# A deeper ring of raw gate/up weight tiles in the SwiGLU job loop, used by the expert phase: loads, splits and their semaphore counts

A Trainium2 kernel in raw Bass, reviewed for correctness before it was run.

## The reference

~~~python
import math
import jax, jax.numpy as jnp
from jax import lax
import numpy as np
D_MODEL = 1024
BATCH = 1
SEQ = 1024
DEPTH = 2
POOL_WINDOWS = (2, 4, 8, 16)
N_POOL_GROUPS = 4
POOL_GROUP = D_MODEL // N_POOL_GROUPS
HEAD_DIM = 64
N_HEADS = D_MODEL // HEAD_DIM
N_KV_HEADS = 4
GROUP_SIZE = N_HEADS // N_KV_HEADS
N_BRANCH = 3
CMP_LEN = 32
CMP_STRIDE = 16
CMP_HIDDEN = 4 * HEAD_DIM
SLC_LEN = 64
N_SEL = 4
WINDOW = 256
Q_BLOCK = 128
FORCED_SCORE = 1.0e4
N_BUCKETS = 32
MAX_DISTANCE = 128
D_FF = (7 * D_MODEL) // 2
N_EXPERTS = 8
TOP_K = 2
EPS = 1e-6
NEG = -1e30
TINY = 1e-30
kernel_name = "yoco_pool_nsa_moe_hybrid"
def rmsnorm(x, g):
    xf = x.astype(jnp.float32)
    y = xf * lax.rsqrt(jnp.mean(xf * xf, axis=-1, keepdims=True) + EPS)
    return (y * g.astype(jnp.float32)).astype(x.dtype)
def masked_softmax(s, mask):
    s = jnp.where(mask, s, NEG)
    m = jnp.max(s, axis=-1, keepdims=True)
    p = jnp.where(mask, jnp.exp(s - m), 0.0)
    return p / jnp.maximum(jnp.sum(p, axis=-1, keepdims=True), TINY)
def rel_bucket(dist):
    n = jnp.maximum(dist, 0)
    max_exact = N_BUCKETS // 2
    nf = jnp.maximum(n, 1).astype(jnp.float32)
    large = max_exact + (jnp.log(nf / max_exact) / math.log(MAX_DISTANCE / max_exact)
                         * (N_BUCKETS - max_exact)).astype(jnp.int32)
    large = jnp.minimum(large, N_BUCKETS - 1)
    return jnp.where(n < max_exact, n, large)
def pool_mixer(h, w_grp, scale):
    B, S, D = h.shape
    hg = h.reshape(B, S, N_POOL_GROUPS, POOL_GROUP)
    csum = jnp.cumsum(hg.astype(jnp.float32), axis=1)
    t = jnp.arange(S)
    pooled = []
    for gi, w in enumerate(POOL_WINDOWS):
        c = csum[:, :, gi]
        prev = jnp.pad(c, ((0, 0), (w, 0), (0, 0)))[:, :S]
        cnt = jnp.minimum(t + 1, w).astype(jnp.float32)[None, :, None]
        pooled.append((c - prev) / cnt)
    pooled = jnp.stack(pooled, axis=2)
    diff = (pooled - hg.astype(jnp.float32)).astype(h.dtype)
    y = jnp.einsum('bsgc,gcd->bsgd', diff, w_grp).reshape(B, S, D)
    return y * scale
def swiglu(h, wg, wu, wd):
    return (jax.nn.silu(h @ wg) * (h @ wu)) @ wd
def moe(h, router, wg, wu, wd):
    B, S, D = h.shape
    xf = h.reshape(-1, D)
    logits = jnp.einsum('nd,de->ne', xf, router, preferred_element_type=jnp.float32)
    top_val, top_idx = lax.top_k(logits, TOP_K)
    gate = jax.nn.softmax(top_val, axis=-1)
    flat_e = top_idx.reshape(-1)
    order = jnp.argsort(flat_e)
    tok = order // TOP_K
    sizes = jnp.bincount(flat_e, length=N_EXPERTS).astype(jnp.int32)
    xs = xf[tok]
    hid = jax.nn.silu(lax.ragged_dot(xs, wg, sizes)) * lax.ragged_dot(xs, wu, sizes)
    ys = lax.ragged_dot(hid, wd, sizes) * gate.reshape(-1)[order][:, None].astype(h.dtype)
    return jnp.zeros_like(xf).at[tok].add(ys).reshape(B, S, D)
def build_shared_kv(x, norm_kv, w_kv, g_k, cmp_pos, cmp_w1, cmp_w2):
    B, S, _ = x.shape
    y = rmsnorm(x, norm_kv)
    kv = (y @ w_kv).reshape(B, S, 2 * N_BRANCH, N_KV_HEADS, HEAD_DIM)
    k_c, v_c, k_s, v_s, k_w, v_w = [kv[:, :, i] for i in range(2 * N_BRANCH)]
    nc = (S - CMP_LEN) // CMP_STRIDE + 1
    idx = np.arange(nc)[:, None] * CMP_STRIDE + np.arange(CMP_LEN)[None, :]
    def compress(z, pos, w1, w2):
        blocks = z[:, idx] + pos[None, None, :, None, :]
        blocks = blocks.transpose(0, 1, 3, 2, 4).reshape(B, nc, N_KV_HEADS, CMP_LEN * HEAD_DIM)
        return jax.nn.silu(blocks @ w1) @ w2
    k_cmp = rmsnorm(compress(k_c, cmp_pos[0], cmp_w1[0], cmp_w2[0]), g_k[0])
    v_cmp = compress(v_c, cmp_pos[1], cmp_w1[1], cmp_w2[1])
    nsb = S // SLC_LEN
    def to_blocks(z):
        return (z.reshape(B, nsb, SLC_LEN, N_KV_HEADS, HEAD_DIM)
                 .transpose(0, 3, 1, 2, 4).reshape(B, N_KV_HEADS, nsb, SLC_LEN * HEAD_DIM))
    k_slc = to_blocks(rmsnorm(k_s, g_k[1]))
    v_slc = to_blocks(v_s)
    pad = ((0, 0), (WINDOW, 0), (0, 0), (0, 0))
    k_win = jnp.pad(rmsnorm(k_w, g_k[2]), pad)
    v_win = jnp.pad(v_w, pad)
    return (k_cmp, v_cmp, k_slc, v_slc, k_win, v_win)
def nsa_mixer(h, w_qg, g_q, w_o, rel_bias, k_cmp, v_cmp, k_slc, v_slc, k_win, v_win):
    B, S, _ = h.shape
    HD = N_HEADS * HEAD_DIM
    G, R, DH = N_KV_HEADS, GROUP_SIZE, HEAD_DIM
    qg = h @ w_qg
    q = rmsnorm(qg[..., :HD].reshape(B, S, G, R, DH), g_q) * (DH ** -0.5)
    gates = jax.nn.sigmoid(qg[..., HD:].astype(jnp.float32)).reshape(B, S, G, R, N_BRANCH).astype(h.dtype)
    nc = k_cmp.shape[1]
    nsb = S // SLC_LEN
    n_sel = min(N_SEL, nsb)
    cmp_start = np.arange(nc) * CMP_STRIDE
    cmp_end = jnp.asarray(cmp_start + CMP_LEN - 1, dtype=jnp.int32)
    slc_start = np.arange(nsb) * SLC_LEN
    overlap = np.clip(np.minimum(cmp_start[:, None] + CMP_LEN, slc_start[None, :] + SLC_LEN)
                      - np.maximum(cmp_start[:, None], slc_start[None, :]), 0, None) / CMP_LEN
    cmp_to_slc = jnp.asarray(overlap, dtype=jnp.float32)
    bias_tab = rel_bias.astype(jnp.float32).reshape(N_BUCKETS, G, R)
    bias_tab_g = bias_tab.transpose(1, 0, 2)
    g_idx = jnp.arange(G)
    jb = jnp.arange(nsb)
    def block(qb):
        t0 = qb * Q_BLOCK
        tq = t0 + jnp.arange(Q_BLOCK)
        qblk = lax.dynamic_slice_in_dim(q, t0, Q_BLOCK, axis=1)
        gblk = lax.dynamic_slice_in_dim(gates, t0, Q_BLOCK, axis=1)
        dc = tq[:, None] - cmp_end[None, :]
        s = jnp.einsum('bqgrd,bcgd->bgrqc', qblk, k_cmp, preferred_element_type=jnp.float32)
        s = s + bias_tab[rel_bucket(dc)].transpose(2, 3, 0, 1)
        p_cmp = masked_softmax(s, dc >= 0)
        o_cmp = jnp.einsum('bgrqc,bcgd->bqgrd', p_cmp.astype(v_cmp.dtype), v_cmp)
        imp = jnp.einsum('bgrqc,cj->bqgj', p_cmp, cmp_to_slc)
        blk_q = tq // SLC_LEN
        valid = jb[None, :] <= blk_q[:, None]
        forced = (jb[None, :] == 0) | (jb[None, :] == blk_q[:, None]) | (jb[None, :] == blk_q[:, None] - 1)
        score = jnp.where(forced[None, :, None, :], FORCED_SCORE,
                          jnp.where(valid[None, :, None, :], imp, NEG))
        _, sel = lax.top_k(score, n_sel)
        sel_t = sel.transpose(0, 2, 1, 3)
        flat = sel_t.reshape(B, G, Q_BLOCK * n_sel)[..., None]
        ks = jnp.take_along_axis(k_slc, flat, axis=2).reshape(B, G, Q_BLOCK, n_sel, SLC_LEN, DH)
        vs = jnp.take_along_axis(v_slc, flat, axis=2).reshape(B, G, Q_BLOCK, n_sel, SLC_LEN, DH)
        pos = sel_t[..., None] * SLC_LEN + jnp.arange(SLC_LEN)
        ds = tq[None, None, :, None, None] - pos
        bias_s = bias_tab_g[g_idx[None, :, None, None, None], rel_bucket(ds)]
        s = jnp.einsum('bqgrd,bgqnld->bgrqnl', qblk, ks, preferred_element_type=jnp.float32)
        s = (s + bias_s.transpose(0, 1, 5, 2, 3, 4)).reshape(B, G, R, Q_BLOCK, n_sel * SLC_LEN)
        mask_s = (ds >= 0).reshape(B, G, 1, Q_BLOCK, n_sel * SLC_LEN)
        p = masked_softmax(s, mask_s).reshape(B, G, R, Q_BLOCK, n_sel, SLC_LEN)
        o_slc = jnp.einsum('bgrqnl,bgqnld->bqgrd', p.astype(vs.dtype), vs)
        kw = lax.dynamic_slice_in_dim(k_win, t0, Q_BLOCK + WINDOW, axis=1)
        vw = lax.dynamic_slice_in_dim(v_win, t0, Q_BLOCK + WINDOW, axis=1)
        kpos = t0 - WINDOW + jnp.arange(Q_BLOCK + WINDOW)
        dw = tq[:, None] - kpos[None, :]
        mw = (dw >= 0) & (dw < WINDOW) & (kpos[None, :] >= 0)
        s = jnp.einsum('bqgrd,bkgd->bgrqk', qblk, kw, preferred_element_type=jnp.float32)
        s = s + bias_tab[rel_bucket(dw)].transpose(2, 3, 0, 1)
        p = masked_softmax(s, mw)
        o_win = jnp.einsum('bgrqk,bkgd->bqgrd', p.astype(vw.dtype), vw)
        return gblk[..., 0:1] * o_cmp + gblk[..., 1:2] * o_slc + gblk[..., 2:3] * o_win
    out = lax.map(block, jnp.arange(S // Q_BLOCK))
    out = out.transpose(1, 0, 2, 3, 4, 5).reshape(B, S, HD)
    return out @ w_o
def setup_inputs(seed: int = 0) -> dict:
    key = jax.random.key(seed)
    ks = iter(jax.random.split(key, 32))
    f32 = jnp.float32
    def nrm(shape, fan_in):
        return jax.random.normal(next(ks), shape, f32) * (fan_in ** -0.5)
    def gain(shape):
        return 1.0 + 0.05 * jax.random.normal(next(ks), shape, f32)
    n_a = DEPTH // 2
    n_b = DEPTH - n_a
    n_dense = (DEPTH + 1) // 2
    n_moe = DEPTH // 2
    HD = N_HEADS * HEAD_DIM
    return {
        "x": jax.random.normal(next(ks), (BATCH, SEQ, D_MODEL), f32),
        "rel_bias": 0.5 * jax.random.normal(next(ks), (N_BUCKETS, N_HEADS), f32),
        "norm_mix": gain((DEPTH, D_MODEL)),
        "norm_ffn": gain((DEPTH, D_MODEL)),
        "pool_w": nrm((n_a, N_POOL_GROUPS, POOL_GROUP, POOL_GROUP), POOL_GROUP),
        "pool_scale": gain((n_a, D_MODEL)),
        "norm_kv": gain((D_MODEL,)),
        "w_kv": nrm((D_MODEL, 2 * N_BRANCH * N_KV_HEADS * HEAD_DIM), D_MODEL),
        "g_k": gain((N_BRANCH, HEAD_DIM)),
        "cmp_pos": 0.1 * jax.random.normal(next(ks), (2, CMP_LEN, HEAD_DIM), f32),
        "cmp_w1": nrm((2, CMP_LEN * HEAD_DIM, CMP_HIDDEN), CMP_LEN * HEAD_DIM),
        "cmp_w2": nrm((2, CMP_HIDDEN, HEAD_DIM), CMP_HIDDEN),
        "w_qg": nrm((n_b, D_MODEL, HD + N_BRANCH * N_HEADS), D_MODEL),
        "g_q": gain((n_b, HEAD_DIM)),
        "w_o": nrm((n_b, HD, D_MODEL), HD),
        "ffn_wg": nrm((n_dense, D_MODEL, D_FF), D_MODEL),
        "ffn_wu": nrm((n_dense, D_MODEL, D_FF), D_MODEL),
        "ffn_wd": nrm((n_dense, D_FF, D_MODEL), D_FF),
        "router": nrm((n_moe, D_MODEL, N_EXPERTS), D_MODEL),
        "moe_wg": nrm((n_moe, N_EXPERTS, D_MODEL, D_FF), D_MODEL),
        "moe_wu": nrm((n_moe, N_EXPERTS, D_MODEL, D_FF), D_MODEL),
        "moe_wd": nrm((n_moe, N_EXPERTS, D_FF, D_MODEL), D_FF),
    }
def reference(x, rel_bias, norm_mix, norm_ffn, pool_w, pool_scale, norm_kv, w_kv, g_k,
              cmp_pos, cmp_w1, cmp_w2, w_qg, g_q, w_o, ffn_wg, ffn_wu, ffn_wd,
              router, moe_wg, moe_wu, moe_wd):
    n_a = DEPTH // 2
    shared = None
    for layer in range(DEPTH):
        h = rmsnorm(x, norm_mix[layer])
        if layer < n_a:
            x = x + pool_mixer(h, pool_w[layer], pool_scale[layer])
        else:
            j = layer - n_a
            x = x + nsa_mixer(h, w_qg[j], g_q[j], w_o[j], rel_bias, *shared)
        h = rmsnorm(x, norm_ffn[layer])
        i = layer // 2
        if layer % 2 == 0:
            x = x + swiglu(h, ffn_wg[i], ffn_wu[i], ffn_wd[i])
        else:
            x = x + moe(h, router[i], moe_wg[i], moe_wu[i], moe_wd[i])
        if layer == n_a - 1:
            shared = build_shared_kv(x, norm_kv, w_kv, g_k, cmp_pos, cmp_w1, cmp_w2)
    return x
_drawn_inputs = setup_inputs
def setup_inputs(seed=0):
    import zlib
    import numpy as np
    out = dict(_drawn_inputs(seed))
    spreads = {}
    factors = {'norm_kv': 2.702, 'g_k': 4.384, 'g_q': 4.023}
    for name, (base, spread) in spreads.items():
        noise = np.random.default_rng([zlib.crc32(name.encode()), seed]).standard_normal(out[name].shape)
        drawn = base * np.exp(spread * noise) if base else spread * noise
        out[name] = __import__('jax').numpy.asarray(drawn.astype(out[name].dtype))
    for name, factor in factors.items():
        out[name] = (out[name] * factor).astype(out[name].dtype)
    return out
~~~

## The kernel before

This version passed the check below.

Parts that the change does not touch are left out, as marked.

~~~python
import concourse.bass as bass
from concourse import mybir
from contextlib import ExitStack, contextmanager
F32, F32R, I32, U32 = mybir.dt.float32, mybir.dt.float32r, mybir.dt.int32, mybir.dt.uint32
ALU, ACT, AX = mybir.AluOpType, mybir.ActivationFunctionType, mybir.AxisListType
SEQ, TILES, EPS = 1024, 8, 1e-6
N_GRP, GRP = 4, 256
N_EXP = 8
N_HEADS, N_KV, DH = 16, 4, 64
N_BUCKETS = 32
NEG, LOWEST = -1e30, -3.0e38
NEAR, CB = 384, 120
VEC = NEAR + 16 * 128
MAX_JOBS, JOB_COUNT_AT, WIDTH_ENDS_AT, WIDTH_COUNTS_AT = 13, 56, 56, 62
JOB_WIDTHS, LONGEST, RECORD_WORDS = (128, 224, 256, 320, 352, 384), 3, 68
ROUTE_AT, ROUTE_CONSTS = {}, 0
for _name, _len in (("down", N_EXP), ("prior", LONGEST * LONGEST * N_EXP * N_EXP), ("record", MAX_JOBS + 1),
                    ("expert", LONGEST * N_EXP), ("index", LONGEST * N_EXP), ("skip", LONGEST * N_EXP), ("skip_tiles", LONGEST * N_EXP), ("place", 128)):
    ROUTE_AT[_name] = (ROUTE_CONSTS, _len)
    ROUTE_CONSTS += _len
@contextmanager
def phase_semaphores(nc):
    taken = []
    def new(name):
        taken.append(nc.alloc_semaphore(name))
# ... lines 26 to 29 left out
P = 128
D = 1024
KT = D // P
FF = 3584
MT = FF // P
GROUP = 2
NG = MT // GROUP
SLOT_TILES = 32
E_REC = 4
DENSE_W = 512
def swiglu_jobs(nc, name, wgu, wd, jobs, n_jobs, gather, y_rows, ident, widths, ready=None, after=None):
    CAP = -(-max(widths) // P)
    with ExitStack() as ctx:
        new_semaphore = ctx.enter_context(phase_semaphores(nc))
        def sb(n, shape, dt=F32):
            return ctx.enter_context(nc.sbuf_tensor(f"{name}_{n}", shape, dt))
        def sem(n):
            return new_semaphore(f"{name}_{n}")
        if ready:
            stage, gu_raw, s_gu_loaded = ready
        else:
            stage, gu_raw = sb("stage", [P, CAP, D]), [sb(f"gu_raw{s}", [P, 2 * D]) for s in range(2)]
            s_gu_loaded = [sem(f"gu_loaded{s}") for s in range(2)]
        ids = sb("ids", [P, CAP], mybir.dt.uint32)
        gu_hi = [sb(f"gu_hi{s}", [P, 2, KT, P], F32R) for s in range(2)]
        gu_lo = [sb(f"gu_lo{s}", [P, 2, KT, P], F32R) for s in range(2)]
        wd_raw = [sb(f"wd_raw{s}", [P, GROUP, D]) for s in range(2)]
        wd_hi = [sb(f"wd_hi{s}", [P, GROUP, D], F32R) for s in range(2)]
        wd_lo = [sb(f"wd_lo{s}", [P, GROUP, D], F32R) for s in range(2)]
        act_gate = [sb(f"act_gate{s}", [P, CAP * P]) for s in range(2)]
        hid = [sb(f"hid{s}", [P, CAP * P]) for s in range(2)]
        hid_hi = [sb(f"hid_hi{s}", [P, GROUP, CAP * P], F32R) for s in range(2)]
        hid_lo = [sb(f"hid_lo{s}", [P, GROUP, CAP * P], F32R) for s in range(2)]
        ht_hi = sb("ht_hi", [P, KT, CAP * P], F32R)
        ht_lo = sb("ht_lo", [P, KT, CAP * P], F32R)
        yacc = sb("yacc", [P, CAP, D])
        ps = [ctx.enter_context(nc.psum_tensor(f"{name}_ps{b}", [P, 512], F32)) for b in range(8)]
        gate_ps, up_ps, y_ps = ps[0:4:2], ps[1:4:2], ps[4:8]
        s_wd_loaded = [sem(f"wd_loaded{s}") for s in range(2)]
        s_gu_hi, s_gu_lo = sem("gu_hi_done"), sem("gu_lo_done")
        s_wd_hi, s_wd_lo = sem("wd_hi_done"), sem("wd_lo_done")
        s_gate, s_gu = sem("gate_done"), sem("gu_done")
        s_silu, s_hid, s_hhi, s_hlo = sem("silu_done"), sem("hid_done"), sem("hid_hi_done"), sem("hid_lo_done")
        s_yready, s_yadded = sem("y_ready"), sem("y_added")
        s_zeroed, s_stored, s_store_seen = sem("yacc_zeroed"), sem("y_stored"), sem("store_seen")
        s_ids, s_rows, s_hid_zeroed = sem("ids_loaded"), sem("rows_loaded"), sem("hid_zeroed")
        s_hid_tr = sem("hid_turned")
        s_tr, s_tr_hi, s_tr_lo = sem("tr_done"), sem("tr_hi_done"), sem("tr_lo_done")
# ... lines 78 to 96 left out
        def each_width(eng, body):
            if len(widths) == 1:
                with eng.Fori(0, job_count(eng)) as j:
                    body(j, widths[0])
                return
            for c in reversed(range(len(widths))):
                count = eng.value_load(jobs[0:1, WIDTH_COUNTS_AT + c:WIDTH_COUNTS_AT + c + 1], min_val=0, max_val=MAX_JOBS)
                with eng.If(count == 0):
                    eng.nop()
                with eng.Else():
                    end = eng.value_load(jobs[0:1, WIDTH_ENDS_AT + c:WIDTH_ENDS_AT + c + 1], min_val=0, max_val=MAX_JOBS)
                    first = 0
                    if c + 1 < len(widths):
                        first = eng.value_load(jobs[0:1, WIDTH_ENDS_AT + c + 1:WIDTH_ENDS_AT + c + 2], min_val=0, max_val=MAX_JOBS)
                    with eng.Fori(first, end) as j:
                        body(j, widths[c])
                eng.nop()
        @block.sync
        def _(sp):
            def source(j):
                return field(sp, j, 0, 0, wd.shape[0] // FF - 1)
            def load_gate_up(ws, j, n, s):
                sp.wait_ge(s_gu_lo, j * MT + n + 1)
                tile = n if not isinstance(n, int) or n < MT else n - MT
                sp.dma_start(gu_raw[s][:, :], wgu[bass.ds((ws * MT + tile) * P, P), :]).then_inc(s_gu_loaded[s], 16)
            def load_down(ws, j, q, b):
                sp.wait_ge(s_wd_lo, j * NG + q + 1)
                src = wd[bass.ds((ws * NG + q) * GROUP * P, GROUP * P), :]
                sp.dma_start(wd_raw[b][:, :, :], src.rearrange("(a p) d -> p a d", p=P)).then_inc(s_wd_loaded[b], 16)
            if not ready:
                first = source(0)
                for s in range(2):
                    load_gate_up(first, 0, s, s)
            with sp.Fori(0, job_count(sp)) as j:
                ws = source(j)
                with sp.Fori(0, NG // 2 - 1) as it:
                    for b in range(2):
                        load_down(ws, j, it * 2 + b, b)
                        for s in range(2):
                            load_gate_up(ws, j, it * 4 + (2 * b + 2 + s), s)
                load_down(ws, j, NG - 2, 0)
                for s in range(2):
                    load_gate_up(ws, j, MT - 2 + s, s)
                load_down(ws, j, NG - 1, 1)
                following = source(j + 1)
                for s in range(2):
                    load_gate_up(following, j, MT + s, s)
            if after:
                sp.wait_ge(s_stored, 16)
                after(sp)
        @block.gpsimd
        def _(pool):
            def clear():
                for b in range(2):
                    pool.memset(hid_hi[b][:, :, :].bitcast(F32), 0.0).then_inc(s_hid_zeroed, 1)
                    pool.memset(hid_lo[b][:, :, :].bitcast(F32), 0.0).then_inc(s_hid_zeroed, 1)
            def fetch(j):
                base = field(pool, j, 1, 0, y_rows.shape[1] - CAP)
                gather(pool, j, base, stage, ids, s_ids, s_rows)
            if not ready:
                fetch(0)
            clear()
            with pool.Fori(0, job_count(pool)) as j:
                pool.memset(yacc[:, :, :], 0.0).then_inc(s_zeroed, 1)
                pool.wait_ge(s_tr, j * KT + KT)
                fetch(j + 1)
                base = field(pool, j, 1, 0, y_rows.shape[1] - CAP)
                pool.wait_ge(s_yadded, j * 24 * NG + (24 + 24 * NG))
                def store(tiles):
                    pool.dma_start(y_rows[:, bass.ds(base, tiles), :], yacc[:, 0:tiles, :]).then_inc(s_stored, 16)
                per_height(pool, j, store)
                pool.wait_ge(s_stored, j * 16 + 16)
                pool.sem_inc(s_store_seen, 1)
        @block.scalar
        def _(act):
            def tr_hi(j1):
                for k in range(KT):
                    act.wait_ge(s_tr, j1 * KT + (k + 1))
                    act.copy(ht_hi[:, k, :], ps[k % 4][:, 0:CAP * P]).then_inc(s_tr_hi, 1)
            def split(j, n, s):
                act.wait_ge(s_gu_loaded[s], j * (8 * MT) + (n - s) * 8 + 16)
                act.wait_ge(s_gu, j * MT + n + 1)
                act.copy(gu_hi[s][:, :, :, :].rearrange("p a k c -> p (a k c)"), gu_raw[s][:, :]).then_inc(s_gu_hi, 1)
            split(0, 0, 0)
            tr_hi(0)
            split(0, 1, 1)
            act.wait_ge(s_hid_zeroed, 4)
            def one_job(j, W):
                def job(W):
                    def silu(N, s):
                        if W == P:
                            act.wait_ge(s_gu, N + 3)
                        else:
                            act.wait_ge(s_gate, N + 1)
                        act.wait_ge(s_hid, N + 1)
                        act.activation(act_gate[s][:, 0:W], gate_ps[s][:, 0:W], ACT.Silu).then_inc(s_silu, 1)
                    def hidhi(N, Q, s, b):
                        act.wait_ge(s_yready, Q * 24 + 24)
                        if W == P:
                            act.wait_ge(s_hid_tr, N + 1)
                            act.copy(hid_hi[b][:, s, 0:W], up_ps[s][:, 0:W]).then_inc(s_hhi, 1)
                        else:
                            act.wait_ge(s_hid, N + 3)
                            act.copy(hid_hi[b][:, s, 0:W], hid[s][:, 0:W]).then_inc(s_hhi, 1)
                    def wdhi(q, b):
                        Q = j * NG + q
                        act.wait_ge(s_wd_loaded[b], j * (8 * NG) + (q - b) * 8 + 16)
                        act.wait_ge(s_yready, Q * 24 + 24)
                        act.copy(wd_hi[b][:, :, :], wd_raw[b][:, :, :]).then_inc(s_wd_hi, 1)
                    def post_and_split(m, q, s, b, first=False):
                        silu(j * MT + m, s)
                        if W == P and not first:
                            turned(m - 1, q if s else q - 1, 1 - s, b if s else 1 - b)
                        split(j, m + 2, s)
                        if W > P:
                            hidhi(j * MT + m, j * NG + q, s, b)
                    def turned(m, q, s, b):
                        hidhi(j * MT + m, j * NG + q, s, b)
                    post_and_split(0, 0, 0, 0, first=True)
                    wdhi(0, 0)
                    post_and_split(1, 0, 1, 0)
                    with act.Fori(0, NG // 2 - 1) as it:
                        m = it * 4
                        post_and_split(m + 2, it * 2 + 1, 0, 1)
                        wdhi(it * 2 + 1, 1)
                        post_and_split(m + 3, it * 2 + 1, 1, 1)
                        post_and_split(m + 4, it * 2 + 2, 0, 0)
                        wdhi(it * 2 + 2, 0)
                        post_and_split(m + 5, it * 2 + 2, 1, 0)
                    post_and_split(MT - 2, NG - 1, 0, 1)
                    wdhi(NG - 1, 1)
                    post_and_split(MT - 1, NG - 1, 1, 1)
                    if W == P:
                        turned(MT - 1, NG - 1, 1, 1)
                job(W)
                tr_hi(j + 1)
            each_width(act, one_job)
        @block.vector
        def _(dve):
            dve.sem_inc(s_hid, 2)
            dve.sem_inc(s_yadded, 24)
            dve.sem_inc(s_gu_lo, 2)
            dve.sem_inc(s_wd_lo, 2)
            dve.sem_inc(s_hlo, 2)
            def tr_lo(j1):
                for k in range(KT):
                    dve.wait_ge(s_tr_hi, j1 * KT + (k + 1))
                    dve.tensor_tensor(ht_lo[:, k, :], ps[k % 4][:, 0:CAP * P], ht_hi[:, k, :], ALU.subtract).then_inc(s_tr_lo, 1)
            def split(j, n, s):
                dve.wait_ge(s_gu_hi, j * MT + n + 1)
                dve.tensor_tensor(gu_lo[s][:, :, :, :].rearrange("p a k c -> p (a k c)"), gu_raw[s][:, :],
                                  gu_hi[s][:, :, :, :].rearrange("p a k c -> p (a k c)"), ALU.subtract).then_inc(s_gu_lo, 1)
            split(0, 0, 0)
            tr_lo(0)
            split(0, 1, 1)
            dve.wait_ge(s_hid_zeroed, 4)
            def one_job(j, W):
                def job(W):
                    tiles = -(-W // P)
                    unit = 12 // tiles
                    def product(N, s):
                        dve.wait_ge(s_silu, N + 1)
                        dve.wait_ge(s_gu, N + 3)
                        dve.tensor_tensor(hid[s][:, 0:W], act_gate[s][:, 0:W],
# ... lines 261 to 265 left out
                    def wdlo(q, b):
                        dve.wait_ge(s_wd_hi, j * NG + q + 1)
                        dve.tensor_tensor(wd_lo[b][:, :, :], wd_raw[b][:, :, :], wd_hi[b][:, :, :], ALU.subtract).then_inc(s_wd_lo, 1)
                    def add_y(q):
                        for u in range(2 * tiles):
                            t, h = u // 2, u % 2
                            dve.wait_ge(s_yready, (j * NG + q) * 24 + (48 + unit * (u + 1)))
                            dve.wait_ge(s_yadded, (j * NG + q) * 24 + unit * (u + 1))
                            dve.tensor_tensor(yacc[:, t, h * 512:(h + 1) * 512], yacc[:, t, h * 512:(h + 1) * 512],
                                              y_ps[u % 4][:, :], ALU.add).then_inc(s_yadded, unit)
                    def post_and_split(m, s, b, first=False):
                        product(j * MT + m, s)
                        if W == P and not first:
                            hidlo(j * MT + (m - 1), 1 - s, b if s else 1 - b)
                        split(j, m + 2, s)
                        if W > P:
                            hidlo(j * MT + m, s, b)
                    post_and_split(0, 0, 0, first=True)
                    wdlo(0, 0)
                    dve.wait_ge(s_zeroed, j + 1)
                    post_and_split(1, 1, 0)
                    with dve.Fori(0, NG // 2 - 1) as it:
                        m = it * 4
                        post_and_split(m + 2, 0, 1)
                        wdlo(it * 2 + 1, 1)
                        add_y(it * 2)
                        post_and_split(m + 3, 1, 1)
                        post_and_split(m + 4, 0, 0)
                        wdlo(it * 2 + 2, 0)
                        add_y(it * 2 + 1)
                        post_and_split(m + 5, 1, 0)
                    post_and_split(MT - 2, 0, 1)
                    wdlo(NG - 1, 1)
                    post_and_split(MT - 1, 1, 1)
                    if W == P:
                        hidlo(j * MT + (MT - 1), 1, 1)
                    add_y(NG - 2)
                    tr_lo(j + 1)
                    add_y(NG - 1)
                job(W)
            each_width(dve, one_job)
        @block.tensor
        def _(pe):
            pe.sem_inc(s_gu, 2)
            pe.sem_inc(s_yready, 48)
            def transpose_rows(j1):
                if not ready:
                    pe.wait_ge(s_rows, j1 * 16 * CAP + 16 * CAP)
                elif not isinstance(j1, int):
                    pe.wait_ge(s_rows, j1 * 16 * CAP)
                for k in range(KT):
                    if k >= 4:
                        pe.wait_ge(s_tr_lo, j1 * KT + (k - 3))
                    for t in range(CAP):
                        last = pe.transpose(ps[k % 4][:, t * P:(t + 1) * P], stage[:, t, k * P:(k + 1) * P], ident)
                    last.then_inc(s_tr, 1)
            transpose_rows(0)
            def one_job(j, W):
                def job(W):
                    tiles = -(-W // P)
                    unit = 12 // tiles
                    def gate_up(n, s):
                        N = j * MT + n
                        pe.wait_ge(s_hid, N + 1)
                        if W == P:
                            pe.wait_ge(s_gu_hi, N + 1)
                            rows_by_weights(n, s)
                            return
                        pe.wait_ge(s_gu_lo, N + 3)
                        for half, (out, done) in enumerate(((gate_ps[s], s_gate), (up_ps[s], s_gu))):
                            for k in range(KT):
# ... lines 337 to 341 left out
                    def rows_by_weights(n, s):
                        both = gate_ps[s][:, 0:2 * P].rearrange("p (a c) -> p a c", a=2)
                        for k in range(KT):
                            pe.matmul(both, ht_hi[:, k, 0:P], gu_hi[s][:, :, k, :], start=(k == 0), stop=False)
                            pe.matmul(both, ht_lo[:, k, 0:P], gu_hi[s][:, :, k, :], start=False, stop=False)
                        pe.wait_ge(s_gu_lo, j * MT + n + 3)
                        for k in range(KT - 1):
                            pe.matmul(both, ht_hi[:, k, 0:P], gu_lo[s][:, :, k, :], start=False, stop=False)
                        for half, done in enumerate((s_gate, s_gu)):
                            pe.matmul(both[:, half, :], ht_hi[:, KT - 1, 0:P], gu_lo[s][:, half, KT - 1, :],
                                      start=False, stop=(half == 1)).then_inc(done, 1)
                    def turn_hidden(n, s):
                        N = j * MT + n
                        pe.wait_ge(s_hid, N + 3)
                        pe.wait_ge(s_hlo, N + 1)
                        pe.transpose(up_ps[s][:, 0:P], hid[s][:, 0:P], ident).then_inc(s_hid_tr, 1)
                    def tile(n, s, first=False):
                        gate_up(n, s)
                        if W == P and not first:
                            turn_hidden(n - 1, 1 - s)
                    def down(q, b):
                        Q = j * NG + q
# ... lines 364 to 389 left out
                    if W == P:
                        turn_hidden(MT - 1, 1)
                        pe.wait_ge(s_hlo, j * MT + MT + 2)
                    else:
                        pe.sem_inc(s_hid_tr, MT)
                    pe.wait_ge(s_hid, j * MT + MT + 2)
                    transpose_rows(j + 1)
                    down(NG - 1, 1)
# ... lines 398 to 406 left out
def row_rstd(pool, chain, rstd, sums, width, minus_half):
    chain.step(pool.tensor_scalar(rstd, sums, 1.0 / width, EPS, ALU.mult, ALU.add))
    return pool.tensor_tensor(rstd, rstd, minus_half, ALU.pow)
def pairs(eng, tile):
    tile(0, 0)
    tile(1, 1)
# ... lines 413 to 421 left out
def pool_mixer(nc, x, gain_mix, gain_ffn, pool_scale, pool_w, bands, x_mid, h_ffn, identity, ident, ffn_jobs, dense_jobs, zeros,
# ... lines 423 to 425 left out
    STAGED = DENSE_W // P
    with ExitStack() as ctx:
        new_semaphore = ctx.enter_context(phase_semaphores(nc))
        def sb(n, shape, dt=F32):
            return ctx.enter_context(nc.sbuf_tensor(f"pool_{n}", shape, dt))
        def sem(n):
            return new_semaphore(f"pool_{n}")
# ... lines 433 to 445 left out
        d_ps = [ctx.enter_context(nc.psum_tensor(f"pool_d{s}", [P, KT, P], F32)) for s in range(2)]
        y_ps = [ctx.enter_context(nc.psum_tensor(f"pool_y{s}", [P, D], F32)) for s in range(2)]
# ... lines 448 to 461 left out
        def _(sp):
# ... lines 463 to 482 left out
            for i in range(TILES):
# ... lines 484 to 487 left out
                if 2 <= i < 4:
                    sp.dma_start(gu_raw[i - 2][:, :], ffn_wgu[(i - 2) * P:(i - 1) * P, :]).then_inc(s_gu_loaded[i - 2], 16)
            sp.wait_ge(s_product, 1)
            sp.dma_start(k_gain_dram, gk[:, :]).then_inc(s_stored, 16)
            store_h(TILES - 1)
            sp.wait_ge(s_vec_made, len(spans))
            sp.dma_start(vec_dram, vec[:, :]).then_inc(s_stored, 16)
            sp.wait_ge(s_small, 32)
            sp.wait_ge(s_stored, 32)
            for s in range(3):
                sp.wait_ge(s_mid_out[s], 16 * len(range(s, TILES, 3)))
                sp.wait_ge(s_hf_out[s], 16 * len(range(s, TILES - STAGED, 3)))
        @block.gpsimd
        def _(pool):
# ... lines 502 to 519 left out
        def _(act):
            def square(source, sums, i, squared):
                if squares_done:
                    act.wait_ge(*squares_done[-1])
                act.activation(squares[:, :], source, ACT.Square, accum_out=sums[:, i:i + 1]).then_inc(squared, 1)
                squares_done.append((squared, i + 1))
            squares_done = []
# ... lines 527 to 534 left out
            for i in range(TILES):
                act.wait_ge(s_d, i + 1)
                if i >= 2:
                    act.wait_ge(s_y, i - 1)
                act.copy(diff[i % 2][:, :, :], d_ps[i % 2][:, :, :]).then_inc(s_diff, 1)
                if i + 3 < TILES:
                    square_x(i + 3)
# ... lines 542 to 585 left out
        def _(pe):
# ... lines 587 to 617 left out
            for n, (a, b) in enumerate(spans):
                pe.matmul(vec_ps[n][0:N_HEADS, 0:b - a], tab[:, :], hot[:, a:b], start=True, stop=True).then_inc(s_vec_mm, 1)
def project_heads(nc, x_mid, y_ffn, w_kvq, w_gate, chunk_gains, k_gain, ident, x1, qkv, kt_dram, qt_dram, gates, raw, w_lo1,
                  side_loads, late_loads, first_sum, s_x_first, s_raw_first):
    C, NC = 512, 5
    HK = KT // 2
    NG3 = 3 * N_HEADS
    STEPS, HEAD_STEPS = NC * TILES, range(TILES, NC * TILES)
    with ExitStack() as ctx:
        new_semaphore = ctx.enter_context(phase_semaphores(nc))
        def sb(n, shape, dt=F32):
            return ctx.enter_context(nc.sbuf_tensor(f"kvq_{n}", shape, dt))
        def sem(n):
            return new_semaphore(f"kvq_{n}")
# ... lines 632 to 647 left out
        acc = [ctx.enter_context(nc.psum_tensor(f"kvq_acc{b}", [P, C], F32)) for b in range(4)]
        t_ps = [ctx.enter_context(nc.psum_tensor(f"kvq_t{s}", [P, KT, P], F32)) for s in range(2)]
# ... lines 650 to 675 left out
        def _(sp):
# ... lines 677 to 712 left out
            for s in range(2):
                sp.wait_ge(s_tout[s], 16 * len(HEAD_STEPS) // 2)
                sp.wait_ge(s_x1_out[s], 16 * TILES // 2)
            sp.wait_ge(s_side, 16 * side)
# ... lines 717 to 752 left out
        def _(act):
# ... lines 754 to 779 left out
            def transposed_x(i):
                act.wait_ge(s_t, i + 1)
                act.copy(xt_hi[:, :, i * P:(i + 1) * P], t_ps[i % 2][:, :, :]).then_inc(s_hi, 1)
            def square_heads(n):
                m = n - TILES
# ... lines 785 to 789 left out
            def head_hi(n):
# ... lines 791 to 797 left out
                if n < 3 * TILES:
                    act.copy(k_view(m % 2)[:, :, 0, :].bitcast(F32R), nrm_heads(m % 2, heads))
                    act.copy(k_view(m % 2)[:, :, 1, :].bitcast(F32R), nrm_heads(m % 2, heads)).then_inc(s_hhi, 1)
                else:
                    act.copy(q_view(m % 2)[:, :, 0, :].bitcast(F32R), nrm_heads(m % 2, heads)).then_inc(s_hhi, 1)
            def transposed_heads(n):
                m = n - TILES
                act.wait_ge(s_htr, m + 1)
                if m >= 2:
                    act.wait_ge(s_tout[m % 2], 16 * (m // 2))
                act.copy(tout[m % 2][:, :], t_ps[m % 2][:, :, :].rearrange("p k t -> p (k t)")).then_inc(s_tout_made, 1)
            load_x(1)
            act.wait_ge(s_gain, 16)
# ... lines 811 to 1006 left out
def compress_keys(nc, zrow, first_w1, pos, w1, w2, kc_gain, ident, kct, vc):
    NBL = 64
    with ExitStack() as ctx:
        new_semaphore = ctx.enter_context(phase_semaphores(nc))
        def sb(n, shape, dt=F32):
            return ctx.enter_context(nc.sbuf_tensor(f"cmp_{n}", shape, dt))
        def sem(n):
            return new_semaphore(f"cmp_{n}")
        MP = SEQ // 2
# ... lines 1016 to 1028 left out
        t_ps = [ctx.enter_context(nc.psum_tensor(f"cmp_t{s}", [P, MP], F32)) for s in range(4)]
        h_ps = [ctx.enter_context(nc.psum_tensor(f"cmp_h{s}", [P, N_KV, NBL], F32)) for s in range(2)]
        o_ps = [ctx.enter_context(nc.psum_tensor(f"cmp_o{s}", [NBL, N_KV, DH], F32)) for s in range(2)]
# ... lines 1032 to 1052 left out
        def _(act):
            act.dma_start(w1_one[:, :, :], w1[1].rearrange("(l p) n -> p l n", p=P)).then_inc(s_w1, 16)
            for z in range(2):
                for g in range(N_KV):
                    act.wait_ge(s_tr, z * N_KV + g + 1)
                    act.copy(zt[z][:, g, 0:MP], t_ps[g][:, :]).then_inc(s_zt, 1)
            for z in range(2):
                for n in range(2):
# ... lines 1061 to 1063 left out
            for a in range(2):
                act.copy(kst[:, :, a, :], kc[:, :, :]).then_inc(s_st, 1)
            act.wait_ge(s_ktr, 1)
            for g in range(N_KV):
                for copy in range(2):
                    act.copy(kct[:, g, copy * NBL:(copy + 1) * NBL], t_ps[g][:, 0:NBL]).then_inc(s_fin, 1)
            act.wait_ge(s_fin, 2 * N_KV)
        @block.vector
# ... lines 1072 to 1141 left out
def attend(nc, qkv, kt_dram, qt_dram, kt, kct, vc, gates, win, cmpb, sel_const, row_valid, ident, ot_dram, side_store, first_sum, shared,
           first_out_weights):
    with ExitStack() as ctx:
        new_semaphore = ctx.enter_context(phase_semaphores(nc))
        def sb(n, shape, dt=F32):
            return ctx.enter_context(nc.sbuf_tensor(f"att_{n}", shape, dt))
        def sem(n):
            return new_semaphore(f"att_{n}")
        R = N_HEADS // N_KV
        NBL, NSB = 64, 16
# ... lines 1152 to 1168 left out
        s_ps = [ctx.enter_context(nc.psum_tensor(f"att_s{s}", [P, SEQ], F32)) for s in range(2)]
        t_ps = [ctx.enter_context(nc.psum_tensor(f"att_t{s}", [P, R, P], F32)) for s in range(2)]
        o_ps = [ctx.enter_context(nc.psum_tensor(f"att_o{s}", [P, 512], F32)) for s in range(2)]
# ... lines 1172 to 1277 left out
        def _(act):
            def copy_pt(m):
# ... lines 1280 to 1282 left out
                rows = NBL if m in first_pt else P
                act.copy(pt[m % 4][0:rows, :, :], t_ps[m % 2][0:rows, :, :]).then_inc(s_pt, 1)
            def scale_even(k):
                u, b = divmod(k, 8)
# ... lines 1287 to 1289 left out
            def copy_out(u):
                act.wait_ge(s_pv, first_pt[u + 1])
                if u >= 2:
                    act.wait_ge(s_ot_out[u % 2], 16 * (u // 2))
                act.copy(ot[u % 2][:, :, :], o_ps[u % 2][:, 0:2 * P].rearrange("p (a q) -> p a q", a=2)).then_inc(s_oevac, 1)
            def values_part(u, b):
                for m in part(u, b):
# ... lines 1297 to 1530 left out
def project_out(nc, ot_rows, w_o, x1, gain, router, ident, x2_rows, h_rows, logits, shared, s_wo_first):
    C, HK = 512, KT // 2
    with ExitStack() as ctx:
        new_semaphore = ctx.enter_context(phase_semaphores(nc))
        def sb(n, shape, dt=F32):
            return ctx.enter_context(nc.sbuf_tensor(f"out_{n}", shape, dt))
        def sem(n):
            return new_semaphore(f"out_{n}")
# ... lines 1539 to 1550 left out
        acc = [ctx.enter_context(nc.psum_tensor(f"out_acc{s}", [P, D], F32)) for s in range(2)]
        t_ps = ctx.enter_context(nc.psum_tensor("out_t", [P, KT, P], F32))
        l_ps = [ctx.enter_context(nc.psum_tensor(f"out_l{s}", [P, N_EXP], F32)) for s in range(2)]
# ... lines 1554 to 1563 left out
        def _(sp):
# ... lines 1565 to 1588 left out
            for s in range(3):
                sp.wait_ge(s_x2_out[s], 16 * len(range(s, TILES, 3)))
            for s in range(2):
                sp.wait_ge(s_h_out[s], 16 * TILES // 2)
# ... lines 1593 to 1601 left out
        def _(act):
            def weights_hi(n):
                c, half = divmod(n, 2)
                act.wait_ge(s_w[n], 16)
                act.copy(w_hi[:, c, half * HK:(half + 1) * HK, :], w_raw[n][:, :, :]).then_inc(s_whi, 1)
            def rows_hi(i):
                act.wait_ge(s_ot[i % 2], 16 * (i // 2 + 1))
                if i >= 2:
                    act.wait_ge(s_mm, i - 1)
                act.copy(ot_hi[i % 2][:, :, :], ot[i % 2][:, :, :]).then_inc(s_othi, 1)
            def turned(i):
                act.wait_ge(s_t, i + 1)
                if i >= 2:
                    act.wait_ge(s_l, i - 1)
                act.copy(hT[i % 2][:, :, :], t_ps[:, :, :]).then_inc(s_hT, 1)
            weights_hi(0)
            rows_hi(0)
# ... lines 1619 to 1709 left out
def route(nc, logits, consts, before, token_ids, slots, weights, jobs, slot_ids):
    E3 = LONGEST * N_EXP
    NR = MAX_JOBS + 1
    with ExitStack() as ctx:
        new_semaphore = ctx.enter_context(phase_semaphores(nc))
        def sb(n, shape, dt=F32):
            return ctx.enter_context(nc.sbuf_tensor(f"route_{n}", shape, dt))
        def sem(n):
            return new_semaphore(f"route_{n}")
# ... lines 1719 to 1741 left out
        c_ps = ctx.enter_context(nc.psum_tensor("route_c", te, F32))
        r_ps = ctx.enter_context(nc.psum_tensor("route_r", te, F32))
        id_ps = ctx.enter_context(nc.psum_tensor("route_id", [P, SLOT_TILES], F32))
# ... lines 1745 to 1761 left out
        def _(act):
            act.wait_ge(s_low, 1)
            act.activation(ratio[:, :], low[:, :], ACT.Exp).then_inc(s_exp, 1)
            act.wait_ge(s_mm, 3)
            act.copy(slot_ids[:, 0:SLOT_TILES], id_ps[:, :]).then_inc(s_ids, 1)
            act.wait_ge(s_ids, 1)
        @block.tensor
        def _(pe):
            pe.wait_ge(s_in, 48)
            pe.wait_ge(s_one, 1)
            pe.wait_ge(s_both, 1)
            pe.matmul(c_ps[:, :, :], ones[:, :], both[:, :, :], start=True, stop=True).then_inc(s_mm, 1)
            pe.matmul(r_ps[:, :, :], lower[:, :], both[:, :, :], start=True, stop=True).then_inc(s_mm, 1)
            for choice in range(2):
                pe.wait_ge(s_hot, choice + 1)
# ... lines 1777 to 1781 left out
        def _(dve):
# ... lines 1783 to 1802 left out
            best(second[:, :, :], rest[:, :, :], top[1][:, :])
            dve.tensor_tensor(both[:, :, :], first[:, :, :], second[:, :, :], ALU.add).then_inc(s_both, 1)
            dve.tensor_tensor(low[:, :], top[1][:, :], top[0][:, :], ALU.subtract).then_inc(s_low, 1)
            dve.wait_ge(s_exp, 1)
# ... lines 1807 to 1866 left out
            NW = len(JOB_WIDTHS)
# ... lines 1868 to 1871 left out
def combine(nc, x, y, slots, weights, out):
    with ExitStack() as ctx:
        new_semaphore = ctx.enter_context(phase_semaphores(nc))
        S = 3
        xt, y1, y2 = ([ctx.enter_context(nc.sbuf_tensor(f"comb_{n}{s}", [P, D], F32)) for s in range(S)] for n in ("x", "y1", "y2"))
        s_x = [new_semaphore(f"comb_x{s}") for s in range(S)]
        s_y = [new_semaphore(f"comb_y{s}") for s in range(S)]
        s_out = [new_semaphore(f"comb_out{s}") for s in range(S)]
        s_sum = new_semaphore("comb_sum")
# ... lines 1881 to 1909 left out
        def _(act):
# ... lines 1911 to 1914 left out
            for s in range(S):
                act.wait_ge(s_out[s], 16 * len(range(s, TILES, S)))
def trunk(nc, x, onehot, rel_bias, gain_mix0, gain_ffn0, gain_ffn1, pool_w, pool_scale, chunk_gains, w_kvq, w_gate, k_gains,
          cmp_pos, cmp_w1, cmp_w2, w_o, ffn_wgu, ffn_wd, router, moe_wgu, moe_wd, bands, identity, win_mask,
          sel_const, row_valid, route_const, before, token_ids, ffn_jobs, out):
    def dram(name, shape, dt=F32):
        return nc.dram_tensor(name, shape, dt, kind="Internal").ap()
# ... lines 1922 to 1929 left out
    with ExitStack() as whole:
        def sb(stack, name, shape, dt=F32):
            return stack.enter_context(nc.sbuf_tensor(name, shape, dt))
# ... lines 1933 to 1936 left out
        s_y_zeroed = nc.alloc_semaphore("y_zeroed")
# ... lines 1938 to 1942 left out
        s_gu_first = [nc.alloc_semaphore(f"gu_first{s}") for s in range(2)]
        s_x_first, s_raw_first, s_wo_first = (nc.alloc_semaphore(n) for n in ("x_first", "raw_first", "wo_first"))
# ... lines 1945 to 1952 left out
        def first_out_weights(sp):
            sp.dma_start(shared[:, :], w_o[0:P, 0:2 * D]).then_inc(s_wo_first, 16)
        def dense_rows(pool, j, base, stage, ids, s_ids, s_rows):
            for t in range(DENSE_W // P):
                pool.dma_start(stage[:, t, :], h_ffn[bass.ds((base + t) * P, P), :]).then_inc(s_rows, 16)
        swiglu_jobs(nc, "ffn", ffn_wgu, ffn_wd, dense_jobs, SEQ // DENSE_W, dense_rows,
                    y_ffn.rearrange("(s p) d -> p s d", p=P), ident, (DENSE_W,), ready, first_sum_inputs)
# ... lines 1960 to 1996 left out
        route(nc, logits, route_const, before, token_ids, slots, weights, jobs, slot_ids)
        def expert_rows(pool, j, base, stage, ids, s_ids, s_rows):
            pool.tensor_copy(ids[:, :], slot_ids[:, bass.ds(base, LONGEST)]).then_inc(s_ids, 1)
            pool.wait_ge(s_ids, j + 1)
            pool.sem_inc(s_ids_seen, 1)
            for t in range(LONGEST):
                pool.indirect_dma_start(out=stage[:, t, :], out_offset=None, in_=h_moe,
                                        in_offset=bass.IndirectOffsetOnAxis(ap=ids[:, t:t + 1], axis=0)).then_inc(s_rows, 16)
        s_ids_seen = nc.alloc_semaphore("ids_seen")
        with nc.Block() as block:
# ... lines 2007 to 2012 left out
_INS = ["x", "onehot", "rel_bias", "gain_mix0", "gain_ffn0", "gain_ffn1", "pool_w", "pool_scale", "chunk_gains", "w_kvq", "w_gate",
# ... lines 2014 to 2023 left out
def shape_constants():
    import numpy as np
    f = np.float32
    hot = np.zeros((N_BUCKETS + 1, VEC), f)
    def put(first, dist):
        last = N_BUCKETS - 1
        for c, (d, b) in enumerate(zip(dist, rel_bucket(dist))):
# ... lines 2031 to 2053 left out
    route = {
# ... lines 2055 to 2057 left out
        "skip": np.tile(JOB_WIDTHS[-1] * np.arange(LONGEST), N_EXP),
        "skip_tiles": np.tile(JOB_WIDTHS[-1] // P * np.arange(LONGEST), N_EXP), "place": np.arange(P),
# ... lines 2060 to 2072 left out
def kernel(x, rel_bias, norm_mix, norm_ffn, pool_w, pool_scale, norm_kv, w_kv, g_k, cmp_pos, cmp_w1, cmp_w2, w_qg, g_q,
# ... lines 2074 to 2104 left out
    for name in _INS:
        v = np.ascontiguousarray(arrays[name])
        ins[f"in_{name}"] = v
        args.append(nc.dram_tensor(f"in_{name}", v.shape, mybir.dt.from_np(v.dtype), kind="ExternalInput").ap())
    out = nc.dram_tensor("out_x", [SEQ, D], F32, kind="ExternalOutput").ap()
# ... lines 2110 to 2113 left out
~~~

## The change

The expert phase should prefetch gate/up weight tiles four deep instead of two, so that weight DMAs run further ahead of the hi/lo splits. The dense phase keeps the two buffers handed to it through `ready`, and all counts are written in terms of `RING = len(gu_raw)`. The first expert tile is loaded at once and the others wait for the gathered rows, so that the row gather is not held up behind weight traffic. At the end of a job the last loads already fetch the next job's first four tiles.

~~~diff
--- before.py
+++ after.py
@@ -47,10 +47,13 @@
             return new_semaphore(f"{name}_{n}")
         if ready:
             stage, gu_raw, s_gu_loaded = ready
         else:
-            stage, gu_raw = sb("stage", [P, CAP, D]), [sb(f"gu_raw{s}", [P, 2 * D]) for s in range(2)]
-            s_gu_loaded = [sem(f"gu_loaded{s}") for s in range(2)]
+            stage, gu_raw = sb("stage", [P, CAP, D]), [sb(f"gu_raw{r}", [P, 2 * D]) for r in range(4)]
+            s_gu_loaded = [sem(f"gu_loaded{r}") for r in range(4)]
+        RING = len(gu_raw)
+        def gu_load_count(j, n, r):
+            return j * (16 // RING * MT) + (n - r) * (16 // RING) + 16
         ids = sb("ids", [P, CAP], mybir.dt.uint32)
         gu_hi = [sb(f"gu_hi{s}", [P, 2, KT, P], F32R) for s in range(2)]
         gu_lo = [sb(f"gu_lo{s}", [P, 2, KT, P], F32R) for s in range(2)]
         wd_raw = [sb(f"wd_raw{s}", [P, GROUP, D]) for s in range(2)]
@@ -114,34 +117,38 @@
         @block.sync
         def _(sp):
             def source(j):
                 return field(sp, j, 0, 0, wd.shape[0] // FF - 1)
-            def load_gate_up(ws, j, n, s):
-                sp.wait_ge(s_gu_lo, j * MT + n + 1)
+            def load_gate_up(ws, j, n, r, first=False):
+                if not first:
+                    sp.wait_ge(s_gu_lo, j * MT + n + (3 - RING))
                 tile = n if not isinstance(n, int) or n < MT else n - MT
-                sp.dma_start(gu_raw[s][:, :], wgu[bass.ds((ws * MT + tile) * P, P), :]).then_inc(s_gu_loaded[s], 16)
+                sp.dma_start(gu_raw[r][:, :], wgu[bass.ds((ws * MT + tile) * P, P), :]).then_inc(s_gu_loaded[r], 16)
             def load_down(ws, j, q, b):
                 sp.wait_ge(s_wd_lo, j * NG + q + 1)
                 src = wd[bass.ds((ws * NG + q) * GROUP * P, GROUP * P), :]
                 sp.dma_start(wd_raw[b][:, :, :], src.rearrange("(a p) d -> p a d", p=P)).then_inc(s_wd_loaded[b], 16)
             if not ready:
                 first = source(0)
-                for s in range(2):
-                    load_gate_up(first, 0, s, s)
+                load_gate_up(first, 0, 0, 0, first=True)
+                sp.wait_ge(s_rows, 16 * CAP)
+                for r in range(1, RING):
+                    load_gate_up(first, 0, r, r, first=True)
+            IN_JOB = NG - RING // 2
             with sp.Fori(0, job_count(sp)) as j:
                 ws = source(j)
-                with sp.Fori(0, NG // 2 - 1) as it:
+                with sp.Fori(0, IN_JOB // 2) as it:
                     for b in range(2):
                         load_down(ws, j, it * 2 + b, b)
                         for s in range(2):
-                            load_gate_up(ws, j, it * 4 + (2 * b + 2 + s), s)
-                load_down(ws, j, NG - 2, 0)
-                for s in range(2):
-                    load_gate_up(ws, j, MT - 2 + s, s)
-                load_down(ws, j, NG - 1, 1)
-                following = source(j + 1)
-                for s in range(2):
-                    load_gate_up(following, j, MT + s, s)
+                            load_gate_up(ws, j, it * 4 + (2 * b + RING + s), (2 * b + s) % RING)
+                for q in range(IN_JOB - IN_JOB % 2, NG):
+                    load_down(ws, j, q, q % 2)
+                    if q == IN_JOB:
+                        following = source(j + 1)
+                    for s in range(2):
+                        n = 2 * q + RING + s
+                        load_gate_up(ws if n < MT else following, j, n, n % RING)
             if after:
                 sp.wait_ge(s_stored, 16)
                 after(sp)
         @block.gpsimd
@@ -172,15 +179,15 @@
             def tr_hi(j1):
                 for k in range(KT):
                     act.wait_ge(s_tr, j1 * KT + (k + 1))
                     act.copy(ht_hi[:, k, :], ps[k % 4][:, 0:CAP * P]).then_inc(s_tr_hi, 1)
-            def split(j, n, s):
-                act.wait_ge(s_gu_loaded[s], j * (8 * MT) + (n - s) * 8 + 16)
+            def split(j, n, s, r):
+                act.wait_ge(s_gu_loaded[r], gu_load_count(j, n, r))
                 act.wait_ge(s_gu, j * MT + n + 1)
-                act.copy(gu_hi[s][:, :, :, :].rearrange("p a k c -> p (a k c)"), gu_raw[s][:, :]).then_inc(s_gu_hi, 1)
-            split(0, 0, 0)
+                act.copy(gu_hi[s][:, :, :, :].rearrange("p a k c -> p (a k c)"), gu_raw[r][:, :]).then_inc(s_gu_hi, 1)
+            split(0, 0, 0, 0)
             tr_hi(0)
-            split(0, 1, 1)
+            split(0, 1, 1, 1)
             act.wait_ge(s_hid_zeroed, 4)
             def one_job(j, W):
                 def job(W):
                     def silu(N, s):
@@ -202,31 +209,31 @@
                         Q = j * NG + q
                         act.wait_ge(s_wd_loaded[b], j * (8 * NG) + (q - b) * 8 + 16)
                         act.wait_ge(s_yready, Q * 24 + 24)
                         act.copy(wd_hi[b][:, :, :], wd_raw[b][:, :, :]).then_inc(s_wd_hi, 1)
-                    def post_and_split(m, q, s, b, first=False):
+                    def post_and_split(m, q, s, b, r, first=False):
                         silu(j * MT + m, s)
                         if W == P and not first:
                             turned(m - 1, q if s else q - 1, 1 - s, b if s else 1 - b)
-                        split(j, m + 2, s)
+                        split(j, m + 2, s, r % RING)
                         if W > P:
                             hidhi(j * MT + m, j * NG + q, s, b)
                     def turned(m, q, s, b):
                         hidhi(j * MT + m, j * NG + q, s, b)
-                    post_and_split(0, 0, 0, 0, first=True)
+                    post_and_split(0, 0, 0, 0, 2, first=True)
                     wdhi(0, 0)
-                    post_and_split(1, 0, 1, 0)
+                    post_and_split(1, 0, 1, 0, 3)
                     with act.Fori(0, NG // 2 - 1) as it:
                         m = it * 4
-                        post_and_split(m + 2, it * 2 + 1, 0, 1)
+                        post_and_split(m + 2, it * 2 + 1, 0, 1, 0)
                         wdhi(it * 2 + 1, 1)
-                        post_and_split(m + 3, it * 2 + 1, 1, 1)
-                        post_and_split(m + 4, it * 2 + 2, 0, 0)
+                        post_and_split(m + 3, it * 2 + 1, 1, 1, 1)
+                        post_and_split(m + 4, it * 2 + 2, 0, 0, 2)
                         wdhi(it * 2 + 2, 0)
-                        post_and_split(m + 5, it * 2 + 2, 1, 0)
-                    post_and_split(MT - 2, NG - 1, 0, 1)
+                        post_and_split(m + 5, it * 2 + 2, 1, 0, 3)
+                    post_and_split(MT - 2, NG - 1, 0, 1, 0)
                     wdhi(NG - 1, 1)
-                    post_and_split(MT - 1, NG - 1, 1, 1)
+                    post_and_split(MT - 1, NG - 1, 1, 1, 1)
                     if W == P:
                         turned(MT - 1, NG - 1, 1, 1)
                 job(W)
                 tr_hi(j + 1)
@@ -241,15 +248,15 @@
             def tr_lo(j1):
                 for k in range(KT):
                     dve.wait_ge(s_tr_hi, j1 * KT + (k + 1))
                     dve.tensor_tensor(ht_lo[:, k, :], ps[k % 4][:, 0:CAP * P], ht_hi[:, k, :], ALU.subtract).then_inc(s_tr_lo, 1)
-            def split(j, n, s):
+            def split(j, n, s, r):
                 dve.wait_ge(s_gu_hi, j * MT + n + 1)
-                dve.tensor_tensor(gu_lo[s][:, :, :, :].rearrange("p a k c -> p (a k c)"), gu_raw[s][:, :],
+                dve.tensor_tensor(gu_lo[s][:, :, :, :].rearrange("p a k c -> p (a k c)"), gu_raw[r][:, :],
                                   gu_hi[s][:, :, :, :].rearrange("p a k c -> p (a k c)"), ALU.subtract).then_inc(s_gu_lo, 1)
-            split(0, 0, 0)
+            split(0, 0, 0, 0)
             tr_lo(0)
-            split(0, 1, 1)
+            split(0, 1, 1, 1)
             dve.wait_ge(s_hid_zeroed, 4)
             def one_job(j, W):
                 def job(W):
                     tiles = -(-W // P)
@@ -272,32 +279,32 @@
                             dve.wait_ge(s_yready, (j * NG + q) * 24 + (48 + unit * (u + 1)))
                             dve.wait_ge(s_yadded, (j * NG + q) * 24 + unit * (u + 1))
                             dve.tensor_tensor(yacc[:, t, h * 512:(h + 1) * 512], yacc[:, t, h * 512:(h + 1) * 512],
                                               y_ps[u % 4][:, :], ALU.add).then_inc(s_yadded, unit)
-                    def post_and_split(m, s, b, first=False):
+                    def post_and_split(m, s, b, r, first=False):
                         product(j * MT + m, s)
                         if W == P and not first:
                             hidlo(j * MT + (m - 1), 1 - s, b if s else 1 - b)
-                        split(j, m + 2, s)
+                        split(j, m + 2, s, r % RING)
                         if W > P:
                             hidlo(j * MT + m, s, b)
-                    post_and_split(0, 0, 0, first=True)
+                    post_and_split(0, 0, 0, 2, first=True)
                     wdlo(0, 0)
                     dve.wait_ge(s_zeroed, j + 1)
-                    post_and_split(1, 1, 0)
+                    post_and_split(1, 1, 0, 3)
                     with dve.Fori(0, NG // 2 - 1) as it:
                         m = it * 4
-                        post_and_split(m + 2, 0, 1)
+                        post_and_split(m + 2, 0, 1, 0)
                         wdlo(it * 2 + 1, 1)
                         add_y(it * 2)
-                        post_and_split(m + 3, 1, 1)
-                        post_and_split(m + 4, 0, 0)
+                        post_and_split(m + 3, 1, 1, 1)
+                        post_and_split(m + 4, 0, 0, 2)
                         wdlo(it * 2 + 2, 0)
                         add_y(it * 2 + 1)
-                        post_and_split(m + 5, 1, 0)
-                    post_and_split(MT - 2, 0, 1)
+                        post_and_split(m + 5, 1, 0, 3)
+                    post_and_split(MT - 2, 0, 1, 0)
                     wdlo(NG - 1, 1)
-                    post_and_split(MT - 1, 1, 1)
+                    post_and_split(MT - 1, 1, 1, 1)
                     if W == P:
                         hidlo(j * MT + (MT - 1), 1, 1)
                     add_y(NG - 2)
                     tr_lo(j + 1)
~~~

## The check

The check is the build for the chip, then a run in the instruction-level simulator with its race detector on. The run must end, and the outputs must be finite and agree with the reference within bounds. The ways it can end:

A. it passes
B. a data race: two accesses to the same memory (SBUF, PSUM or DRAM) that nothing orders, a PSUM bank conflict among them
C. a semaphore race: a wait that different increments can meet, or an increment or clear that is not ordered with a wait and can change what the wait sees
D. deadlock or hang: instructions wait on each other for ever, whether the build finds the cycle, the simulator stops, or the run times out
E. NaN or inf turns up in an output or on the way
F. wrong values: finite, but they differ from the reference by more than the check allows
G. a read of memory that was never written or still holds another tile's data, or an access out of bounds
H. the build refuses the kernel: no space, an operand or instruction that the hardware rules do not allow, or a check of the builder such as low-precision accumulation
I. the chip stops the program with an error

## The review, before the run

Constants: MT = 28, NG = 14. The dense phase has RING = 2 and CAP = 4; the expert phase has RING = 4 and CAP = 3.

**Slot mapping.** Tile n belongs in slot n % RING. In the SP loop n = 4·it + 2b + RING + s, stored at `(2 * b + s) % RING`, which agrees for both rings. ACT and DVE split tile m+2 from slots 2, 3, then 0, 1, 2, 3 per trip, then 0, 1 for tiles 28 and 29. MT is a multiple of 4, so the mapping carries into the next job. Safe.

**Load counts.** For RING = 4 `gu_load_count` gives 112j + 4(n−r) + 16. Each slot gets seven loads of 16 per job, which is 112. Tile 28 of job j needs 112(j+1) + 16, its eighth load. For RING = 2 the old formula returns. Safe.

**Reuse of a raw slot.** `s_gu_lo` starts at 2 and reads N+3 after the split of tile N. Loading N waits for N + 3 − RING, so tile N−RING has been read by DVE. DVE's read follows ACT's through `s_gu_hi`. At most one load per slot semaphore is in flight. Safe.

**Deadlock.** At step q the loads wait for 28j + 2q + 3 + s, the same values as before the change; only the tile fetched is later. `load_down` keeps its place and wait. The trip count is 6 for both rings, with q = 12 and 13 peeled off. No new cycle appears.

**New wait.** `sp.wait_ge(s_rows, 16 * CAP)` needs 48, exactly the three gathers of `fetch(0)`, and none of them depends on SP. `fetch(1)` starts only after `s_tr` reaches 8, which itself follows 48 on PE. The wait cannot be met by the wrong gathers.

**Next job's source.** `following` is read at q = 12 for RING = 4, before its first use at n = 28. `ws` is still needed for `load_down(13)`; separate loaded values are already kept alive elsewhere, such as `first` and `end`. Small risk.

**Space.** By the shapes, the expert phase now takes about 178 KiB per partition, against about 184 KiB for the dense phase including its stage and raw buffers. The trn2 limit is about 208 KiB. Likely fits.

**Numerics.** The same tiles meet the same operands in the same order. No value change is expected.

**End of the last job.** This place deserves the least trust. With RING = 4, SP fetches tiles 28, 29, 30 and 31 in every job. ACT's last splits in a job are `post_and_split(MT - 2, NG - 1, 0, 1, 0)` and `post_and_split(MT - 1, NG - 1, 1, 1, 1)`, which consume 28 and 29. Tiles 30 and 31 are awaited only by `post_and_split(0, ...)` and `post_and_split(1, ...)` of the following job. After the last job there is none.

The final increments of `s_gu_loaded[2]` and `s_gu_loaded[3]` therefore meet no wait. The SP tail waits only `if after:`, and then only on `s_stored`. With two buffers every prefetched tile was consumed, so this debt is new.

A barrier between engines orders the issue of such an SP load, not its landing. The Trainium skill's DMA page says the completion semaphore is the ordering a kernel author has.

Two consequences follow:
- The four load semaphores come from `phase_semaphores`, whose visible part collects them in `taken`. If they are cleared and handed to the next phase, as its name and list suggest, the two pending +16 increments are unordered with the clear and with later waits on the same numbers.
- `gu_raw[2]` would start about 28 KiB into the phase's space. `combine` allocates nine 4 KiB tiles, 36 KiB. With stack-like allocation, `y2` buffers lie on `gu_raw[2]`, which an unobserved DMA still writes.

In time the transfers probably land during the last down products, so values should be right. A detector that follows ordering would still object. The semaphore clear comes before `combine` touches the memory, so the semaphore report is likelier first. The omitted body of `phase_semaphores` and the block exit leave doubt between C and B.

Chances: A 13%, B 34%, C 44%, D 2%, E 1%, F 1%, G 1%, H 3%, I 1%.

Forecast: C.

## The result

The version failed with a semaphore race.

~~~text
SemaphoreRace: Pool (I-24017) clears semaphore 109:moe_gu_loaded2 from 912 to 0 but is not ordered after these increments of it, which may then land after it:
  SP (I-15376) (incremented it to 912)
~~~

## The repair

A later version passed the same check. Against the failing version:

~~~diff
--- before.py
+++ after.py
@@ -142,18 +142,22 @@
                         for s in range(2):
                             load_gate_up(ws, j, it * 4 + (2 * b + RING + s), (2 * b + s) % RING)
                 for q in range(IN_JOB - IN_JOB % 2, NG):
                     load_down(ws, j, q, q % 2)
                     if q == IN_JOB:
                         following = source(j + 1)
                     for s in range(2):
                         n = 2 * q + RING + s
                         load_gate_up(ws if n < MT else following, j, n, n % RING)
+            if RING > 2:
+                ended = job_count(sp)
+                for r in range(2, RING):
+                    sp.wait_ge(s_gu_loaded[r], gu_load_count(ended, r, r))
             if after:
                 sp.wait_ge(s_stored, 16)
                 after(sp)
         @block.gpsimd
         def _(pool):
             def clear():
                 for b in range(2):
                     pool.memset(hid_hi[b][:, :, :].bitcast(F32), 0.0).then_inc(s_hid_zeroed, 1)
                     pool.memset(hid_lo[b][:, :, :].bitcast(F32), 0.0).then_inc(s_hid_zeroed, 1)
~~~

## Why

The fault is an unmatched prefetch at the end of the expert phase's job loop. With `RING = 4`, the SP tail loop `for q in range(IN_JOB - IN_JOB % 2, NG):` runs q = 12 and q = 13. It issues `load_gate_up` for n = 2q + 4 + s, so tiles 28 and 29 and then 30 and 31. Tiles 30 and 31 go to slots 2 and 3 and belong to the next job.

The consumers did not move with the loads. On ACT, a job's last splits come from `post_and_split(MT - 2, NG - 1, 0, 1, 0)` and `post_and_split(MT - 1, NG - 1, 1, 1, 1)`, which split tiles 28 and 29. Tiles 30 and 31 are awaited only by the next job's `post_and_split(0, 0, 0, 0, 2, first=True)` and `post_and_split(1, 0, 1, 0, 3)`. After the last job no such trip exists.

The count in the message fits. For slot 2, `gu_load_count(j, n, r)` is 112j + 4(n − 2) + 16. The value 912 equals 112·8 + 16, so eight jobs ran, and the last load is tile 30 of job 7: 784 + 112 + 16 = 912. ACT's last wait on that semaphore is for tile 26 of job 7: 784 + 96 + 16 = 896. The final increment of 16 therefore has no waiter.

No engine that Pool was ordered after had observed that DMA's completion when Pool cleared the semaphore. Ordering Pool after SP's issue of the load does not order it after the load's completion. The detector reports exactly this: Pool clears `moe_gu_loaded2` "from 912 to 0" without being ordered after the increment to 912.

Slots 0 and 1 do not have the fault, because the splits of tiles 28 and 29 wait for their final counts. For the same reason the old two-buffer form balanced: its last prefetch was tiles 28 and 29.

The repair adds, after the job loop, `ended = job_count(sp)` and, for r = 2 and 3, `sp.wait_ge(s_gu_loaded[r], gu_load_count(ended, r, r))`. With eight jobs that value is 112·8 + 16 = 912 for both slots. At most one load per slot is in flight, so only the last load can bring the count there.

SP thus observes both completions before it leaves its part of the block, and the later clear is ordered after them. This is a cure: the data has landed as well as the increment. The test `if RING > 2` only spares the dense phase a needless call of `job_count`, since `range(2, RING)` is empty there. Every line of the repair serves this fault.

Some points stay open. The message names only slot 2. Slot 3 has the same arithmetic, and the repair treats it the same way, but no run reports it. The review's second hazard, a late DMA into `gu_raw[2]` after its memory is reused, was not reported either. The lines that issue the clear lie in omitted code, so of its place only the engine and instruction id in the message are known.

## On a chip

It could do harm: an increment that lands after the clear would leave a count in a semaphore that may be reused, and a late write could hit reused SBUF. The Trainium skill's DMA page supports this, since it names the completion semaphore as the ordering a kernel author has and asks that a DMA semaphore be 0 at first use. By the code the loads are issued well before the last job's final products and store, so a late landing is unlikely, and no chip run is shown.

## The review in hindsight

The review named the fault and the letter. The deciding step was to count loads against waits past the last trip: "After the last job there is none." It then put the result as "The final increments of `s_gu_loaded[2]` and `s_gu_loaded[3]` therefore meet no wait", which for slot 2 is the message's increment to 912.

Two further steps carried it from leftover count to semaphore race. It noted that a barrier orders the issue of such an SP load and not its landing. It also read `phase_semaphores` with its `taken` list as a place where semaphores are cleared, and reasoned that the clear precedes any memory reuse. The 34% left on B reflects code that was not visible. No real flaw shows in the steps that led to the forecast.

## What to carry to other kernels

When a prefetch ring is deepened, count the loads issued past the last trip and find a wait for each one, slot by slot. Loads for a trip that never comes still increment a semaphore and write a buffer. Before the semaphore is cleared or the buffer released, have some engine wait for the final full count, and order the clear or the reuse after that wait. For a load that SP issues, an ordering after SP does not stand in for that wait.
